# A change to a kernel

A Trainium2 kernel in raw Bass. Each change is traced through the code before it is run; then its result is given, and at the end why.

## The inputs

From the reference program:

~~~python
D_MODEL = 2048
BATCH = 1
SEQ = 256
DEPTH = 1
HEAD_DIM = 128
SB_HEADS = 8
DSA_HEADS = 8
IDX_HEADS = 16
IDX_DIM = 64
TOPK_MAX = 256
D_FF = 5632
CONV_WIDTH = 3
Q_BLOCK = 128
ROPE_THETA = 10000.0
NORM_EPS = 1e-6
N_MOD = 6
SB_WIDTH = SB_HEADS * HEAD_DIM
DSA_WIDTH = DSA_HEADS * HEAD_DIM
IDX_Q_WIDTH = IDX_HEADS * IDX_DIM
IN_SPLIT_SIZES = (SB_WIDTH, SB_WIDTH, SB_WIDTH, DSA_WIDTH, DSA_WIDTH, DSA_WIDTH,
                  IDX_Q_WIDTH, IDX_DIM, IDX_HEADS, D_MODEL, D_MODEL)
IN_WIDTH = 3 * SB_WIDTH + 3 * DSA_WIDTH + IDX_Q_WIDTH + IDX_DIM + IDX_HEADS + 2 * D_MODEL
N_META = 16
CONV_W = D_MODEL // 2
N_CONV_GROUPS = 16
CONV_K = 3
RWKV_W = D_MODEL // 2
HEAD_N = 64
N_RWKV_HEADS = RWKV_W // HEAD_N
DECAY_LORA = 96
AAA_LORA = 96
GATE_LORA = 256
FFN_K = 3
RMS_EPS = 1e-6
GN_EPS = 64e-5
DECAY_SCALE = math.exp(-0.5)
CONV_COLS = 3 * CONV_W
RWKV_COLS = 3 * RWKV_W + DECAY_LORA + AAA_LORA + GATE_LORA
IN_COLS = CONV_COLS + RWKV_COLS
def setup_inputs(seed=0):
    out = dict(first_inputs(seed))
    for name, value in second_inputs(seed + 1).items():
        if name != "x":
            out[name + "_2"] = value
    return out
def setup_inputs(seed=0):
    import zlib
    import numpy as np
    out = dict(_drawn_inputs(seed))
    spreads = {}
    factors = {'conv_b': 4.674,
     'w_decay_up_2': 8.0,
     'a_up_2': 3.4,
     'k_k_2': 8.0,
     'ln_x_w_2': 2.995,
     'ln_x_b_2': 7.735}
    for name, (base, spread) in spreads.items():
        noise = np.random.default_rng([zlib.crc32(name.encode()), seed]).standard_normal(out[name].shape)
        drawn = base * np.exp(spread * noise) if base else spread * noise
        out[name] = jnp.asarray(drawn.astype(out[name].dtype))
    for name, factor in factors.items():
        out[name] = (out[name] * factor).astype(out[name].dtype)
    return out
~~~

## The kernel

This version passes the check below. Parts that the changes do not touch are left out, as marked.

~~~python
import math
from contextlib import ExitStack
import numpy as np
import concourse.bass as bass
from concourse import mybir
F32 = mybir.dt.float32
F32R = mybir.dt.float32r
I32 = mybir.dt.int32
ACT = mybir.ActivationFunctionType
ALU = mybir.AluOpType
AX = mybir.AxisListType.X
P = 128
D = 2048
WORK = 18432
KD = D // P
T = 256
META = 16
NT = META + T
# ... lines 19 to 26 left out
SLOT = KH * UNIT
NSLOT = 4
LATE = 512
# ... lines 30 to 54 left out
KW = W // P
# ... lines 56 to 86 left out
    if phase in CROSSED and first(i) and u < 4:
# ... lines 88 to 90 left out
    return 2 if phase in CROSSED and first(i) and s == 0 else 2 * s + 1
# ... lines 92 to 98 left out
    count, before = [0] * NSLOT, {}
    for name, iters, units, slots, dmas in STREAM:
        before[name] = list(count)
# ... lines 102 to 105 left out
    count, before = 0, {}
    for name, iters, units, _, _ in STREAM:
        before[name] = count
# ... lines 109 to 152 left out
def build(nc, A, out):
    before, unit0 = landed_before(), units_before()
    with ExitStack() as ctx:
# ... lines 156 to 164 left out
        bank = ctx.enter_context(nc.psum_tensor("bank", [P, 8, 512], F32))
        ring = sb("ring", [P, NSLOT, SLOT])
        whi_at = cursor[0]
        whi = sb("whi", [P, 2, SLOT], F32R)
        wlo = sb("wlo", [P, 2, SLOT], F32R)
        res = sb("res", [P, KD, NT])
        hx_at = cursor[0]
        hx = sb("hx", [P, KD, 2, NT], F32R)
        hhi, hlo = hx[:, :, 0, :], hx[:, :, 1, :]
        hT = sb("hraw", [P, KD, 2, NT], at=hx_at)[:, :, 1, :]
# ... lines 175 to 182 left out
        consts = sb("consts", [P, cwidth])
# ... lines 184 to 191 left out
        rms = sb("rms", [P, NT], at=xs_at + 4 * 4 * NT)
# ... lines 193 to 206 left out
        work = sb("work", [P, WORK])
# ... lines 208 to 219 left out
        def carve(*shapes, of=None):
            at, views, whole = 0, [], work if of is None else of
# ... lines 222 to 236 left out
        def weights(slot, k, n):
            return ring[:, slot, 0:k * n].rearrange("p (k n) -> p k n", k=k)
        def parts(u, k, n):
            return tuple(w[:, u % 2, 0:k * n].rearrange("p (k n) -> p k n", k=k) for w in (whi, wlo))
        params_in, consts_in = sem("params_in"), sem("consts_in")
        x_loaded = sem("x_loaded")
        landed = [sem(f"landed{s}") for s in range(NSLOT)]
        hi_done, lo_done, used = sem("hi_done"), sem("lo_done"), sem("used")
        x_hi, x_lo = sem("x_hi"), sem("x_lo")
        tile_done = sem("tile_done")
        h_scaled, h_hi, h_lo, h_meta = sem("h_scaled"), sem("h_hi"), sem("h_lo"), sem("h_meta")
        y_hi, y_lo = sem("y_hi"), sem("y_lo")
        ada_used = sem("ada_used")
        late_landed = [sem(f"late_landed{n}") for n in range(NSLOT)]
# ... lines 251 to 253 left out
        rms_ready, gated, gates_spilled, gates_landed = (
            sem(n) for n in ("rms_ready", "gated", "gates_spilled", "gates_landed"))
# ... lines 256 to 259 left out
        squared, summed, rooted = (sem(n) for n in ("squared", "summed", "rooted"))
# ... lines 261 to 272 left out
        c_landed, c_ready = sem("c_landed"), sem("c_ready")
# ... lines 274 to 297 left out
        def multiplied(eng, phase, u, i):
            eng.wait_ge(used, twice(phase, u, i) + 2)
        def twice(phase, u, i):
            return i * (2 * PLAN[phase][2]) + 2 * (unit0[phase] + u)
        def half_of(t, u, h, n):
            return t[:, u % 2, h * SLOT // 2:(h * SLOT + n) // 2]
        def round_half(phase, u, i, h, n=SLOT):
            if h == 0:
                arrived(nc.scalar, phase, u, i)
# ... lines 307 to 320 stand in the diff
        def is_split(pe, phase, u, h, i):
            pe.wait_ge(lo_done, twice(phase, u, i) + (h + 1))
        KI_N = KH * 144
        def first_half_read(eng, phase):
            eng.wait_ge(used, twice(phase, PLAN[phase][2] - 1, PLAN[phase][1] - 1) + 1)
        def all_read(eng, phase):
            multiplied(eng, phase, PLAN[phase][2] - 1, PLAN[phase][1] - 1)
# ... lines 328 to 341 left out
        def round_x(phase, u, i, srcs):
            if isinstance(i, int) and i == 0 and u < 2:
                pass
            else:
                nc.scalar.wait_ge(used, twice(phase, u, i) - 2)
# ... lines 347 to 352 left out
        def rest_x(phase, u, i, srcs):
            nc.vector.wait_ge(x_hi, x_number(phase, u, i) + 1)
            at = 0
            for src in srcs:
                n = src.shape[-1]
                last = nc.vector.tensor_tensor(xlo[:, u % 2, at:at + n], src, xhi[:, u % 2, at:at + n].bitcast(F32), ALU.subtract)
                at += n
            last.then_inc(x_lo, 1)
        def threefold(out_ap, a, b, start, stop):
            kw = dict(skip_group_check=True)
            nc.tensor.matmul(out_ap, a[0], b[0], start=start, stop=False, **kw)
            nc.tensor.matmul(out_ap, a[0], b[1], start=False, stop=False, **kw)
            return nc.tensor.matmul(out_ap, a[1], b[0], start=False, stop=stop, **kw)
        def twofold(b, a, x, start, stop):
            kw = dict(skip_group_check=True)
# ... lines 368 to 378 left out
        mergedT = work[:, 4 * KW * T:6 * KW * T].rearrange("p (k t) -> p k t", k=KD)
# ... lines 380 to 382 left out
        kiT = lowT[:, 12, :]
        relu = lowT[:, 13:16, :].rearrange("p a t -> p (a t)")
        posf = lowT[:, 12, :]
        posi = lowT[:, 13, :].bitcast(I32)
        small = small[:, 0, :]
        c_all = work[:, 6 * KW * T - 5 * LATE:6 * KW * T - 5 * LATE + D]
        c_chunk = [work[:, WORK - 2 * LATE:WORK - LATE], work[:, WORK - LATE:WORK]]
        c_late = c_chunk + [consts[:, cw["past"][0]:cw["past"][0] + LATE], work[:, WORK - 3 * LATE:WORK - 2 * LATE]]
        yb_at = KW * T
        gate_a = work[:, 0:KD * T].rearrange("p (a t) -> p a t", a=KD)
        def ada_tile(u):
            return work[:, u % ADA_SLOTS * D:(u % ADA_SLOTS + 1) * D]
        wo_ring = work[:, 0:NSLOT * LATE].rearrange("p (a n) -> p a n", a=NSLOT)
        past, seen = const("past"), const("seen")
        assert UP_END <= WORK - 3 * LATE
        gates_at = 2 * 8 * T + KD * T + 2 * KD * T
        gates = work[:, gates_at:gates_at + 2 * T].rearrange("p (a t) -> p a t", a=2)
        assert gates_at + 4 * T <= WORK - 2 * LATE
        ropeA, ropeB = work[:, gates_at:gates_at + 2 * T], work[:, gates_at + 2 * T:gates_at + 4 * T]
# ... lines 402 to 416 left out
        tiles = work[:, 0:7 * KW * NT].rearrange("p (k t) -> p k t", k=7 * KW)
# ... lines 418 to 425 left out
        raM, bM, kM, vM = carve((8, 2, C), (8, C), (8, C), (8, C), of=ring[:, 0:2, :].rearrange("p a n -> p (a n)"))
        NMs = (NM0, NM1)
        NL_meta, TT_meta, G_meta = carve((8, P), (8, C), (8, C), of=ring[:, 2, :])
        NM_meta, = carve((8, C), of=ring[:, 3, :])
# ... lines 430 to 439 left out
        spare_const = consts[:, cw["past"][0]:cw["seen"][1]]
        per_token, per_token2 = spare_const[:, 0:NT], spare_const[:, NT:2 * NT]
        zt = bs
        halves_of_p = [slice(0, C), slice(C, P)]
# ... lines 444 to 458 left out
        def pairs_of(at, g):
            return slice(at + 2 * (g - 1), at + 2 * g)
# ... lines 461 to 472 left out
        def phase_end(eng, n, meet=True, stands_for=1):
            eng.drain().then_inc(phase_done, stands_for)
            if meet:
                eng.wait_ge(phase_done, 3 * n)
        @block.sync
        def _(sp):
# ... lines 479 to 506 stand in the diff
                    return lo_done, twice(name, u, i) + 2
                def body(i):
                    for u in range(per):
                        if first(i) and u < slots:
                            if free[u] is not None:
                                sp.wait_ge(*free[u])
                        else:
                            sp.wait_ge(*read(u - slots, i))
                        for dst, src in units(u, i):
                            sp.dma_start(dst, src).then_inc(landed[u % slots], 16)
                repeat(sp, count, body)
                for s in range(slots):
                    free[s] = read(per - slots + s, count - 1)
# ... lines 520 to 537 left out
            phase("sb", halves_of("sb", A["w_in"], lambda s: SB_OFF + s * W, UNIT))
            wv = feature_major(A["w_in"])
            def ki_units(u, i):
                w144, k = weights(u, KH, 144), slice(u * KH, (u + 1) * KH)
# ... lines 542 to 545 left out
            phase("qi", halves_of("qi", A["w_in"], lambda s: QI_OFF + s * UNIT, 0))
            phase("dsa", halves_of("dsa", A["w_in"], lambda s: DSA_OFF + s * W, UNIT))
            def merge_units(u, i):
                if u >= 2:
                    return half_unit(A["w_oab"], u, u, i * UNIT)
                return half_unit(A["w_in"], u, u, i * UNIT + (GATE_OFF + D))
            phase("merge", merge_units)
            phase("wo", row_units(A["w_oab"]))
            def up_units(name, w):
                return halves_of(name, w, lambda s: (s % 2) * F + (s // 2) * UNIT, 2 * UNIT)
            phase("up", up_units("up", A["w_up"]))
            phase("down", row_units(A["w_down"]))
            w2 = A["w_in_2"]
            phase("rkv", halves_of("rkv", w2, lambda s: RW_OFF + s * UNIT, W))
            def lora_units(u, i):
                k = slice((u % 2) * KH, (u % 2 + 1) * KH)
# ... lines 562 to 565 left out
            sp.wait_ge(*free[3])
            sp.dma_start(ring[0:LORA, 3, 0:W], A["w_decay_up_2"]).then_inc(lora_landed, 16)
            sp.dma_start(ring[0:LORA, 3, W:2 * W], A["a_up_2"]).then_inc(lora_landed, 16)
            phase("conv2", halves_of("conv2", w2, lambda s: s * W, UNIT))
            sp.wait_ge(loraup_tiles, 2 * KW)
            sp.wait_ge(w1_done, 1)
            sp.dma_start(weights(3, 2, W), feature_major(A["g_up_2"])).then_inc(lora_landed, 16)
            free[3] = (gate_tiles, KW)
            free[0] = free[1] = (tok_done, 4)
            free[2] = (y_done, 1)
            def mix_units(u, i):
                v = feature_major(A["w_out_2"])[:, 2 * u:2 * u + 2, :]
                return [(weights(u % NSLOT, 2, W), v[:, :, i * W:(i + 1) * W])]
            phase("mix2", mix_units)
            phase("up2", up_units("up2", A["w_gate_up_2"]))
            phase("down2", row_units(A["w_down_2"]))
            multiplied(sp, "up2", PLAN["up2"][2] - 1, PLAN["up2"][1] - 1)
            sp.dma_start(g_rows[:], A["g_rows"]).then_inc(params_in, 16)
            for b in range(8):
                t, q = b // 4, b % 4
                sp.wait_ge(tile_done, TOLD["result"] + b + 1)
                sp.dma_start(out[:, t, q * 512:(q + 1) * 512], weighed[:, b, :]).then_inc(stored, 16)
            sp.wait_ge(stored, 8 * 16)
        norms = {"act": 0, "pe": 0, "dve": 0}
# ... lines 590 to 593 left out
        def row_made(eng, b):
            if b in (5, 7):
                eng.wait_ge(used, twice("down2", PLAN["down2"][2] - 1, PLAN["down2"][1] - 1) + (b - 3) // 2)
            else:
                eng.wait_ge(f_done, 6 * (KF - 1) + (1, 2, 3, 4, 5, None, 6)[b])
        def square_tiles(n, ks, src, ready=None):
            for k in ks:
                if ready:
                    ready(k)
                squares_made["act"] += 1
                nc.scalar.activation(sq[:, k, 0:n], src(k), ACT.Square).then_inc(squared, 1)
        def load_root_table():
            n = norms["act"]
            nc.scalar.activation(root_table[:, n:n + 1], epsc[:, 0:1], ACT.Sqrt)
        def norm_root(act, n):
            norms["act"] += 1
            act.wait_ge(summed, norms["act"])
            nc.scalar.activation(rms[:, 0:n], bank[:, 0, 0:n], ACT.Sqrt, scale=1.0 / D, bias=epsc[:, 0:1]).then_inc(rooted, 1)
        def norm_pe(pe, n, free=None, free_squares=1, added=False):
            if free:
                pe.wait_ge(*free)
            made = squares_made["pe"]
            squares_made["pe"] += KD
            ks = [0] + list(range(KD // 2, KD)) if added else list(range(KD))
            for k in ks:
# ... lines 619 to 624 left out
        def root_of_groups(act, n, norm):
            width, _ = token_groups(n)
            norms["act"] += 1
            act.wait_ge(summed, 2 * norm)
            nc.scalar.activation(rms[:, 0:width], bank[:, 0, 0:width], ACT.Sqrt, scale=1.0 / D, bias=epsc[:, 0:1]).then_inc(rooted, 1)
        def sums_by_group(pe, n, free, free_squares=1, added=False):
            width, starts = token_groups(n)
            pe.wait_ge(*free)
            made = squares_made["pe"]
            squares_made["pe"] += KD
            ks = [0] + list(range(KD // 2, KD)) if added else list(range(KD))
            for k in ks:
                pe.wait_ge(squared, made + max(KD // 2 + 1 if added else free_squares, k + 1))
                for g, at in enumerate(starts):
                    last = nc.tensor.matmul(bank[32 * g:32 * g + 32, 0, 0:width], ones[:, 0:32], sq[:, k, at:at + width],
                                            start=k == 0, stop=k == KD - 1, skip_group_check=True)
            last.then_inc(summed, 1)
        def spread_groups(pe, n, norm):
            width, starts = token_groups(n)
            pe.wait_ge(rms_ready, norm + 1)
            for g, at in enumerate(starts):
                last = nc.tensor.matmul(bank[:, 7, at:at + width], const("ident")[:, 32 * g:32 * g + 1].to_broadcast([P, P]), rms[:, 0:width],
                                        start=True, stop=True, skip_group_check=True)
            last.then_inc(summed, 1)
        def inverse_of_groups(dve, n):
            width, _ = token_groups(n)
            norms["dve"] += 1
            dve.wait_ge(rooted, norms["dve"])
            nc.vector.reciprocal(rms[:, 0:width], rms[:, 0:width]).then_inc(rms_ready, 1)
        handed = {"act": 0, "dve": 0}
        def hand_act(n, shift=None, before_last=None, beside={}):
            m = handed["act"]
            handed["act"] += 1
            for k in range(KD):
# ... lines 659 to 663 left out
                if shift is None:
                    ins = nc.scalar.activation(hhi[:, k, 0:n], hT[:, k, 0:n], ACT.Copy)
                else:
                    ins = nc.scalar.activation(hhi[:, k, 0:n], hT[:, k, 0:n], ACT.Identity, bias=shift[:, k:k + 1])
                ins.then_inc(h_hi, 1)
        def hand_scaled(src, g, n, k):
            nc.vector.scalar_tensor_tensor(hT[:, k, 0:n], src[:, k, :], g[:, k:k + 1], bank[:, 7, 0:n], ALU.mult, ALU.mult)\
                .then_inc(h_scaled, 1)
        def hand_rest(n, shift, k):
            nc.vector.wait_ge(h_hi, KD * handed["dve"] + k + 1)
            nc.vector.scalar_tensor_tensor(hlo[:, k, 0:n], hT[:, k, 0:n], shift[:, k:k + 1],
                                           hhi[:, k, 0:n].bitcast(F32), ALU.add, ALU.subtract).then_inc(h_lo, 1)
        x1 = res[:, :, META:NT]
        h1 = (hhi[:, :, 0:T], hlo[:, :, 0:T])
        hx1 = hx[:, :, :, 0:T]
        @block.tensor
        def _(pe):
# ... lines 681 to 683 left out
            def keep_warm(b, count):
                for _ in range(count):
                    nc.tensor.matmul(bank[:, b, 0:T], ones[:], consts[:, 0:T], start=True, stop=True)
            def tile_handed(k):
                pe.wait_ge(h_lo, KD * (handed_on[0] - 1) + k + 1)
            def hand_over(quarter):
# ... lines 690 to 703 stand in the diff
            def halves(quarter, k=KH):
                return range(quarter % 2 * (k // 2), (quarter % 2 + 1) * (k // 2))
            def project(phase, n, i, token_major, dst, between=None):
                for quarter in range(4):
                    half = quarter // 2
                    if first(i) and n == 0 and quarter == 0 and phase == "sb":
                        pe.wait_ge(gated, 1)
                    is_split(pe, phase, 2 * n + half, quarter % 2, i)
                    w = parts(half, KH, UNIT)
                    for t in range(2):
                        tt = slice(t * P, (t + 1) * P)
                        for k in halves(quarter):
                            kk_ = half * KH + k
                            to, start, stop = bank[:, dst, t * T:(t + 1) * T], kk_ == 0 and t == 0, half == 1 and k == KH - 1
                            if token_major:
                                a, b = [x[:, kk_, tt] for x in h1], [x[:, k, :] for x in w]
                            else:
                                a, b = [x[:, k, tt] for x in w], [x[:, kk_, :] for x in h1]
                            last = threefold(to, a, b, start, stop)
                    last.then_inc(used, 1)
# ... lines 724 to 765 left out
            for quarter in range(4):
                half = quarter // 2
                is_split(pe, "ki", half, quarter % 2, 0)
                w = [half_of(x, half, quarter % 2, KI_N).rearrange("p (k n) -> p k n", k=KH // 2) for x in (whi, wlo)]
                tiles_in = [(k, quarter * (KH // 2) + k) for k in range(KH // 2)]
                for k, kk_ in tiles_in:
                    threefold(bank[:, 0, 0:T], [x[:, k, 0:P] for x in w], [x[:, kk_, :] for x in h1], kk_ == 0, kk_ == KD - 1)
                for k, kk_ in tiles_in:
                    last = threefold(bank[0:IDX_HEADS, 0, T:2 * T], [x[:, k, P:144] for x in w], [x[:, kk_, :] for x in h1],
                                     False, kk_ == KD - 1)
                last.then_inc(used, 1)
# ... lines 777 to 790 left out
            for s in range(4):
                pe.wait_ge(*qi_free[s])
                for quarter in range(4):
# ... lines 794 to 801 left out
                    last.then_inc(used, 1)
# ... lines 803 to 852 left out
            def merge(i):
# ... lines 854 to 857 left out
                for quarter in range(4):
# ... lines 859 to 866 left out
                    last.then_inc(used, 1)
# ... lines 868 to 871 left out
                for s, b in enumerate((OUT_A, OUT_B)):
# ... lines 873 to 875 left out
                    for h in range(2):
# ... lines 877 to 884 left out
                        last.then_inc(used, 1)
            repeat(pe, 8, merge)
            phase_end(pe, 6, meet=False, stands_for=4)
            def quarter_of_pair(phase, s, u, quarter, i, rhs, width, free, wide=False):
# ... lines 889 to 913 left out
                last.then_inc(used, 1)
# ... lines 915 to 919 left out
            def token_sums(n):
                pe.wait_ge(tok_squared, KD * n)
                cols = slice(0 if n == 1 else MIX_AT, NT)
                for k in range(KD):
                    part = slice(k % 4 * 32, k % 4 * 32 + 32)
                    last = nc.tensor.matmul(bank[part, 6, cols], ones[:, 0:32], tok_squares[:, k, cols], start=k < 4, stop=k >= KD - 4,
                                            skip_group_check=True)
# ... lines 927 to 974 left out
            def by_rows_to_tokens(phase, bank_free):
                _, count, per, _, _ = PLAN[phase]
                def body(i):
                    for u in range(per):
                        pe.wait_ge(x_lo, x_number(phase, u, i) + 1)
                        for t in range(2):
                            a = [xs[:, u % 2, n, t * P:(t + 1) * P] for n in range(2)]
                            for q in range(4):
# ... lines 983 to 988 left out
                                last.then_inc(used if t == 1 and q % 2 else f_done, 1)
                repeat(pe, count, body)
            def by_rows(phase, bank_free):
                _, count, per, _, _ = PLAN[phase]
                def body(i):
                    for u in range(per):
                        pe.wait_ge(x_lo, x_number(phase, u, i) + 1)
                        b = [xs[:, u % 2, n, 0:T] for n in range(2)]
                        for h in range(2):
# ... lines 998 to 1004 left out
                            last.then_inc(used, 1)
# ... lines 1006 to 1019 left out
            linear("up", lambda s: (hx1, T, True), free=lambda i, q: pe.wait_ge(joined, i * 8 + (q - 7)))
# ... lines 1021 to 1315 left out
            gup = ring[:, 3, 0:2 * W].rearrange("p (k n) -> p k n", k=2)
# ... lines 1317 to 1358 left out
            def mix(i):
                for u in range(8):
                    pe.wait_ge(x_lo, x_number("mix2", u, i) + 1)
                    w = parts(u, 2, W)
                    for k in range(2):
                        is_split(pe, "mix2", u, k, i)
                        for m in range(KW):
# ... lines 1366 to 1370 left out
                            last = threefold(bank[:, m, 0:NMIX], [x[:, k, m * P:(m + 1) * P] for x in w],
                                             [x[:, u % 2, k * NMIX:(k + 1) * NMIX] for x in (xhi, xlo)], u == 0 and k == 0,
                                             u == 7 and k == 1)
                        last.then_inc(used, 1)
# ... lines 1375 to 1387 left out
                if b // 2 % 2 == 0:
                    pe.wait_ge(gate_scaled, 40 + b // 4 * 2 + b % 2 + 1)
                else:
                    pe.wait_ge(joined, UP_TILES + 40 + b // 4 * 2 + b % 2 + 1)
            by_rows_to_tokens("down2", pair_read)
            phase_end(pe, 22, meet=False)
            phase_end(pe, 23)
# ... lines 1395 to 1407 stand in the diff
            def modulation(k):
                act.wait_ge(ada_used, 2 * k + 2)
                nc.scalar.activation(mod[:, 0, k:k + 1], mod[:, 0, k:k + 1], ACT.Identity, bias=param("b_ada", k))
                step(nc.scalar.activation(gain[:, 0, k:k + 1], mod[:, 1, k:k + 1], ACT.Identity, scale=param("g_mix", k),
                                          bias=mod[:, 2, k:k + 1]))
# ... lines 1413 to 1419 stand in the diff
                        nc.scalar.activation(c_chunk[n], c_all[:, n * LATE:(n + 1) * LATE], ACT.Copy).then_inc(c_ready, 1)
                act.wait_ge(h_scaled, k + 1)
                h_of = dict(scale=gain[:, 0, k:k + 1], bias=mod[:, 0, k:k + 1])
                nc.scalar.activation(hhi[:, k, 0:T], hT[:, k, 0:T], ACT.Identity, **h_of)
                nc.scalar.activation(hT[:, k, 0:T], hT[:, k, 0:T], ACT.Identity, **h_of).then_inc(h_hi, 1)
                if k + 1 < KD:
                    modulation(k + 1)
            handed["act"] += 1
            round_unit("sb", 0, 0)
            for q in range(2):
                act.wait_ge(used, twice("ga", KD - 1, 0) + q + 1)
                nc.scalar.activation(gate_a[:, q * KW:(q + 1) * KW, :].rearrange("p a t -> p (a t)"),
                                     bank[:, 4 * q:4 * q + 4, :].rearrange("p b t -> p (b t)"), ACT.Sigmoid).then_inc(gated, 1)
                if q == 0:
                    round_unit("sb", 1, 0)
# ... lines 1435 to 1456 left out
            def sb(i, last):
                if not first(i):
                    step.begin(i - 1, 2)
                round_unit("sb", 2, i)
                round_unit("sb", 3, i)
# ... lines 1462 to 1470 left out
                round_unit("sb", 4, i)
                round_unit("sb", 5, i)
# ... lines 1473 to 1479 left out
                ahead(round_unit, "sb", i, last)
# ... lines 1481 to 1491 left out
            ahead(round_unit, "ki", 0, True)
            sb_weights(4)
            for u in range(2, 8):
                round_unit("qi", u, 0)
                if u == 3:
                    attended(4, o_done, yaT)
            def head_relus(h0, h1):
                for h in range(h0, h1):
# ... lines 1500 to 1539 left out
            def merge(i, last):
                if first(i):
                    act.wait_ge(y_lo, 1)
                    for n in range(2, NCHUNK):
                        act.dma_start(c_late[n], A["c_rows"][:, n * LATE:(n + 1) * LATE]).then_inc(c_landed, 16)
# ... lines 1545 to 1549 left out
                if first(i):
                    act.wait_ge(c_landed, 48)
# ... lines 1552 to 1594 left out
            square_tiles(T, range(KD), lambda k: x1[:, k, :], lambda k: act.wait_ge(tile_done, TOLD["wo"] + k + 1))
            root_of_groups(act, T, 1)
            round_half("up", 1, 0, 1)
            act.dma_start(res[:, :, 0:META], A["metaT"]).then_inc(x_loaded, 16)
# ... lines 1599 to 1651 left out
            nc.scalar.activation(hhi[:, :, 0:META], hT[:, :, 0:META], ACT.Copy).then_inc(h_meta, 1)
            by_rows_act("down", lambda u, i: [tile(actT, i * 4 + u)], (acted, KF))
            phase_end(act, 10, meet=False)
            def hand_raw(ready, src, dst, g, then=None):
                for f in range(KD):
                    act.wait_ge(tile_done, ready + f + 1)
                    nc.scalar.activation(dst(hhi, f), src(f), ACT.Copy, scale=g[:, f:f + 1]).then_inc(h_hi, 1)
# ... lines 1659 to 1827 left out
            def mix(i, last):
# ... lines 1829 to 1834 left out
                for u in range(2, 8):
# ... lines 1836 to 1838 left out
                    round_unit("mix2", u, i)
                    if last and u == 4:
                        square_tiles(NMIX, range(KW), lambda k: mixT[:, k, MIX_AT:NT], lambda k: act.wait_ge(evac["mix2"], k + 1))
                if last:
                    load_root_table()
                    round_unit("up2", 0, 0)
                    round_half("up2", 1, 0, 0)
                else:
                    for u in range(2):
                        round_x("mix2", u, i + 1, src(u))
                        round_unit("mix2", u, i + 1)
            rotated(act, 2, mix)
            phase_end(act, 18, meet=False)
            square_tiles(NMIX, range(KW, KD), lambda k: mixT[:, k, MIX_AT:NT], lambda k: act.wait_ge(evac["mix2"], k + 1))
            root_of_groups(act, NMIX, 2)
            round_half("up2", 1, 0, 1)
            phase_end(act, 19, meet=False)
            hand_raw(TOLD["mixed"], lambda f: with_halo(res, f), with_halo, param("g_pre_ffn"))
# ... lines 1857 to 1878 left out
            for b in range(8):
# ... lines 1880 to 1882 left out
                if b % 4 == 3:
                    act.wait_ge(f_squared, b + 1)
                    step(nc.scalar.activation(f_squares[:, 0, 0:4], f_sums[:, 4 * t:4 * t + 4], ACT.Copy, accum_out=f_means[:, t:t + 1]))
                    nc.scalar.activation(f_means[:, t:t + 1], f_means[:, t:t + 1], ACT.Sqrt, scale=1.0 / D, bias=epsc[:, 0:1])\
                        .then_inc(rooted, 1)
            phase_end(act, 23)
        @block.vector
        def _(dve):
# ... lines 1891 to 1916 left out
            def ada_sum(u):
                dve.wait_ge(ada_landed[u % ADA_SLOTS], 16 * (u // ADA_SLOTS + 1))
                row = ada_tile(u)
                nc.vector.scalar_tensor_tensor(row, row, 1.0, c_all, ALU.mult, ALU.mult,
                                               accum_out=mod[:, u % 2, u // 2:u // 2 + 1]).then_inc(ada_used, 1)
            def scale_tile(k):
                nc.vector.tensor_tensor(hT[:, k, 0:T], x1[:, k, :], rms[:, 0:T], ALU.mult).then_inc(h_scaled, 1)
            ada_sum(0)
# ... lines 1925 to 1946 stand in the diff
            rest_unit("sb", 1, 0)
            dve.wait_ge(consts_in, 32)
            phase_end(dve, 1, meet=False)
            phase_end(dve, 2, meet=False)
            turn(0)
            turn(1)
            dve.wait_ge(c_ready, 3)
            def late_sum(before, j, c, cs, at, ring_=late_ring):
                n = j % NSLOT
                dve.wait_ge(late_landed[n], before * (16 // NSLOT) + 16 * (j // NSLOT + 1))
# ... lines 1957 to 1985 left out
            def sb_differences(i):
                for e in range(2):
                    dve.wait_ge(s_done, i * 2 + (e - 1))
                    nc.vector.tensor_tensor(s_b[:, e, :], s_a[:, e, :], bank[:, 6 + e, 0:384], ALU.subtract)\
# ... lines 1990 to 2144 left out
            nc.vector.tensor_tensor(yas[:, :, 1, :], yaT, yas[:, :, 0, :].bitcast(F32), ALU.subtract).then_inc(y_lo, 1)
            def y_rest(h):
                ks = slice(h * KW // 2, (h + 1) * KW // 2)
                dve.wait_ge(y_hi, 2 + h)
                nc.vector.tensor_tensor(ybs[:, ks, 1, :], ybT[:, ks, :], ybs[:, ks, 0, :].bitcast(F32), ALU.subtract).then_inc(y_lo, 1)
# ... lines 2150 to 2214 left out
            def add_gated(phase, gate):
                for f in range(KD):
# ... lines 2217 to 2220 left out
                    nc.vector.scalar_tensor_tensor(x1[:, f, :], bank[:, f // 2, (f % 2) * T:(f % 2 + 1) * T], gate[:, f:f + 1],
                                                   x1[:, f, :], ALU.mult, ALU.add).then_inc(tile_done, 1)
# ... lines 2223 to 2233 left out
            for at in range(KD + 2):
# ... lines 2235 to 2242 left out
                if at in (9, 10, 11, 14):
                    rest_half("up", *{9: (1, 0, 0), 10: (1, 0, 1), 11: (2, 0, 0), 14: (2, 0, 1)}[at])
            handed["dve"] += 1
            phase_end(dve, 8, meet=False)
            def linear_dve(phase, read, inverses=None, then=None, beside=None):
                _, count, per, _, _ = PLAN[phase]
                def body(i, last):
# ... lines 2250 to 2261 left out
                    for s in range(2 if crossed else 0, per // 2):
                        if s == 2 and first(i) and phase == "up2":
                            for quarter in range(4):
                                dve.wait_ge(res_turned, 2 * quarter + 2)
                                take_turned(quarter, 1, nc.vector.tensor_copy).then_inc(turned_back, 1)
                                rest_half(phase, 6 + quarter // 2, i, quarter % 2)
# ... lines 2268 to 2318 left out
            dve.wait_ge(late_used, 4 * LATE_ROWS + NCHUNK * KD)
            late_total(LATE_ROWS, LATE_ROWS + KD)
            step(nc.vector.tensor_scalar(mod[:, 5, :], mod[:, 5, :], 1.0, None, ALU.add))
            phase_end(dve, 9, meet=False)
            gf, gp, gm = param("g_final"), param("g_pre_mix"), param("g_pre_ffn")
            nc.vector.tensor_tensor(twice_scaled[:], gf, gp, ALU.mult)
            nc.vector.tensor_tensor(gf_squared[:], gf, gf, ALU.mult)
# ... lines 2326 to 2332 stand in the diff
            nc.vector.tensor_tensor(hlo[:, :, 0:META], hT[:, :, 0:META], hhi[:, :, 0:META].bitcast(F32), ALU.subtract)
            by_rows_dve("down", lambda u, i: [tile(actT, i * 4 + u)])
            def rest_raw(src, dst, g, k):
                dve.wait_ge(h_hi, KD * handed["dve"] + k + 1)
                nc.vector.scalar_tensor_tensor(dst(hlo, k), src(k), g[:, k:k + 1], dst(hhi, k).bitcast(F32),
                                               ALU.mult, ALU.subtract).then_inc(h_lo, 1)
            def behind_halo(x, f):
# ... lines 2340 to 2342 left out
            for at in range(KD + 3):
                if at == 0:
                    first_half_read(dve, "down")
                if at == KW:
                    rest_half("rkv", 1, 0, 0)
                    all_read(dve, "down")
                if at < KD:
                    nc.vector.scalar_tensor_tensor(x1[:, at, :], bank[:, at // 2, (at % 2) * T:(at % 2 + 1) * T], mod[:, 5, at:at + 1],
                                                   x1[:, at, :], ALU.mult, ALU.add).then_inc(tile_done, 1)
                if at >= 3:
                    rest_raw(lambda f: x1[:, f, :], behind_halo, twice_scaled, at - 3)
                if at == KW + 3:
                    rest_half("rkv", 1, 0, 1)
# ... lines 2356 to 2359 left out
            def token_inverses(n):
                dve.wait_ge(tok_taken, 3 if n == 1 else 6)
                cols = slice(0 if n == 1 else MIX_AT, NT)
                step(nc.vector.reciprocal(per_token[:, cols], per_token[:, cols]))
                if n == 1:
# ... lines 2365 to 2369 left out
                    step(nc.vector.reciprocal(second, second))
# ... lines 2371 to 2389 left out
            def norm_first(k0, k1):
                for k in range(k0, k1):
                    nc.vector.scalar_tensor_tensor(x1[:, k, :], x1[:, k, :], param("g_final", k), first_inverse, ALU.mult, ALU.mult)\
# ... lines 2393 to 2411 left out
            def beside_conv2(k):
# ... lines 2413 to 2416 left out
                elif k < 4:
                    half = slice(4 * (k - 2), 4 * (k - 1))
# ... lines 2419 to 2424 left out
                elif k == 8:
                    dve.wait_ge(kk_rooted, 1)
                    nc.vector.reciprocal(per_head, per_head).then_inc(kk_inverse, 1)
# ... lines 2428 to 2434 left out
                elif k == 20:
# ... lines 2436 to 2440 left out
                    nc.vector.tensor_tensor(lw[:, :, 0:META], cums[:, :, 0:META], lw[:, :, 0:META], ALU.subtract).then_inc(cum_done, 1)
# ... lines 2442 to 2585 left out
            dve.wait_ge(lo_done, twice("conv2", 5, 3) + 2)
# ... lines 2587 to 2674 left out
            nc.vector.reciprocal(y_heads, y_heads).then_inc(kk_inverse, 1)
# ... lines 2676 to 2714 left out
            def add_mixed(at):
# ... lines 2716 to 2719 left out
                if 0 <= k < KD:
                    step.wait()
                    nc.vector.tensor_tensor(res[:, k, MIX_AT:NT], res[:, k, MIX_AT:NT], mixT[:, k, MIX_AT:NT], ALU.add).then_inc(tile_done, 1)
# ... lines 2723 to 2773 left out
            def inverse(t):
                dve.wait_ge(rooted, norms["dve"] + t + 1)
# ... lines 2776 to 2798 left out
        def _(pool):
            pool.wait_ge(phase_done, 3 * 2)
            def late_loads(before, count, row, starts=False, ring_=late_ring):
                for j in range(count):
                    if not starts or j >= NSLOT:
                        pool.wait_ge(late_used, before + (j + 1 - NSLOT))
# ... lines 2805 to 2807 left out
                    nc.gpsimd.dma_start(ring_[:, j % NSLOT:j % NSLOT + 1, :], v[:, :, c * LATE:(c + 1) * LATE])\
                        .then_inc(late_landed[j % NSLOT], 16)
# ... lines 2810 to 2817 left out
            pool.wait_ge(consts_in, 32)
# ... lines 2819 to 2823 left out
            pool.wait_ge(lo_done, twice("conv2", 3, 3) + 2)
# ... lines 2825 to 2827 left out
            pool.wait_ge(lo_done, twice("conv2", 4, 3) + 2)
            nc.gpsimd.memset(vM, 0.0).then_inc(zeroed, 1)
            for g in range(NG):
                for l in range(levels(g)):
# ... lines 2832 to 2834 left out
                    if n == 1:
                        pool.wait_ge(used, twice("conv2", 5, 3) + 2)
# ... lines 2837 to 2917 left out
~~~

## The check

Each version is built for the chip and then run in the instruction-level simulator with its race detector on. The run must end, and the outputs must be finite and agree with the reference within bounds. A version can fail by a data race, a semaphore race, a deadlock, NaN or inf, wrong values, a read of memory that it has not written, or a refusal by the build. The simulator fills memory that was never written with NaN and refuses most reads of bytes that still belong to an earlier tile. The race detector takes semaphore waits and drains, with what follows from them, as order. Queue order serves between TensorE's matmuls and transposes, except in the row-tile case below; on another engine it does not order a compute instruction's write after an earlier compute instruction's read, whatever the distance. It also counts as data races, when nothing orders them, two engines on one PSUM bank and 32-partition quadrant, reads included; two matmuls from different row tiles of one tiling mode into one bank and quadrant; and two Pool instructions in which different Q7 cores both read or both write the same 16 partitions, the cores being counted from each operand's start partition. A wait on an engine's compute instruction covers its earlier compute instructions. Most reads of SBUF or PSUM bytes last written under another tensor's name are refused, padding included.

## Change 1, to the kernel above

~~~diff
--- before.py
+++ after.py
@@ -307,14 +307,14 @@
             if unit0[phase] or u >= 2 or not isinstance(i, int) or i:
                 nc.scalar.wait_ge(used, twice(phase, u, i) + (h - 3))
             nc.scalar.activation(half_of(whi, u, h, n), ring[:, u % PLAN[phase][3], h * n // 2:(h + 1) * n // 2], ACT.Copy)\
-                .then_inc(hi_done, 1)
+                .then_inc(hi_done, 2 if phase == "ga" else 1)
         def round_unit(phase, u, i, n=SLOT):
             for h in range(2):
                 round_half(phase, u, i, h, n)
         def rest_half(phase, u, i, h, n=SLOT):
             nc.vector.wait_ge(hi_done, twice(phase, u, i) + (h + 1))
             nc.vector.tensor_tensor(half_of(wlo, u, h, n), ring[:, u % PLAN[phase][3], h * n // 2:(h + 1) * n // 2],
-                                    half_of(whi, u, h, n).bitcast(F32), ALU.subtract).then_inc(lo_done, 1)
+                                    half_of(whi, u, h, n).bitcast(F32), ALU.subtract).then_inc(lo_done, 2 if phase == "ga" else 1)
         def rest_unit(phase, u, i, n=SLOT):
             for h in range(2):
                 rest_half(phase, u, i, h, n)
@@ -479,28 +479,31 @@
             def ada_row(u):
                 f = u % 2 * KD + u // 2
                 return feature_major(A["w_ada_turned"])[:, f:f + 1, :]
-            sp.dma_start(c_all, A["c_rows"]).then_inc(c_landed, 16)
+            def load_x(half):
+                ks = slice(half * KW, (half + 1) * KW)
+                sp.dma_start(res[:, ks, META:NT], A["xT"][:, ks, :]).then_inc(x_loaded, 16)
             def load_ada(u):
                 if u >= ADA_SLOTS:
                     sp.wait_ge(ada_used, u - ADA_SLOTS + 1)
                 sp.dma_start(ada_tile(u).unsqueeze(1), ada_row(u)).then_inc(ada_landed[u % ADA_SLOTS], 16)
+            load_x(0)
+            sp.dma_start(c_all, A["c_rows"]).then_inc(c_landed, 16)
             load_ada(0)
+            load_x(1)
             load_ada(1)
-            sp.dma_start(res[:, :, META:NT], A["xT"]).then_inc(x_loaded, 16)
             sp.dma_start(params[:], A["params"]).then_inc(params_in, 16)
             for k in range(KD):
                 if k >= NSLOT:
-                    sp.wait_ge(lo_done, twice("ga", k - NSLOT, 0) + 2)
+                    sp.wait_ge(used, twice("ga", k - NSLOT, 0) + 2)
                 sp.dma_start(weights(k % NSLOT, 1, D), feature_major(A["w_in"])[:, k:k + 1, GATE_OFF:GATE_OFF + D])\
                     .then_inc(landed[k % NSLOT], 16)
                 for u in (2 * k + 2, 2 * k + 3):
                     if u < 2 * KD:
                         load_ada(u)
-                if k == 4:
-                    sp.dma_start(consts[:], A["consts"]).then_inc(consts_in, 16)
+            sp.dma_start(consts[:], A["consts"]).then_inc(consts_in, 16)
             sp.wait_ge(ada_used, 2 * KD)
             sp.dma_start(posi, A["pos"]).then_inc(consts_in, 16)
-            free = [(lo_done, twice("ga", KD - NSLOT + s, 0) + 2) for s in range(NSLOT)]
+            free = [(used, twice("ga", KD - NSLOT + s, 0) + 2) for s in range(NSLOT)]
             def phase(name, units):
                 _, count, per, slots, _ = PLAN[name]
                 def read(u, i):
@@ -690,14 +693,16 @@
                 pe.wait_ge(h_lo, KD * (handed_on[0] - 1) + (quarter + 1) * (KD // 4))
             handed_on[0] += 1
             for k in range(KD):
-                for h in range(2):
-                    is_split(pe, "ga", k, h, 0)
-                    if h == 0:
-                        tile_handed(k)
-                    for m in range(h * KW, (h + 1) * KW):
-                        last = threefold(bank[:, m // 2, (m % 2) * T:(m % 2 + 1) * T], [x[:, k % 2, m * P:(m + 1) * P] for x in (whi, wlo)],
-                                         [x[:, k, :] for x in h1], k == 0 and m % 2 == 0, False)
-                    last.then_inc(used, 1)
+                is_split(pe, "ga", k, 0, 0)
+                tile_handed(k)
+                for m in range(KW):
+                    last = threefold(bank[:, m // 2, (m % 2) * T:(m % 2 + 1) * T], [x[:, k % 2, m * P:(m + 1) * P] for x in (whi, wlo)],
+                                     [x[:, k, :] for x in h1], k == 0 and m % 2 == 0, False)
+                last.then_inc(used, 1)
+                for m in range(KW, KD):
+                    last = nc.tensor.matmul(bank[:, m // 2, (m % 2) * T:(m % 2 + 1) * T], ring[:, k % NSLOT, m * P:(m + 1) * P],
+                                            hT[:, k, 0:T], start=k == 0 and m % 2 == 0, stop=False, skip_group_check=True)
+                last.then_inc(used, 1)
             pe.wait_ge(consts_in, 32)
             phase_end(pe, 1, meet=False)
             phase_end(pe, 2, meet=False)
@@ -1395,13 +1400,15 @@
         @block.scalar
         def _(act):
             step = Steps(act, act_step)
+            act.wait_ge(x_loaded, 16)
+            square_tiles(T, range(KW), lambda k: x1[:, k, :])
             act.wait_ge(c_landed, 16)
             nc.scalar.activation(c_all, c_all, ACT.Silu).then_inc(c_ready, 1)
             act.wait_ge(ones_set, 1)
-            act.wait_ge(x_loaded, 16)
             load_root_table()
-            square_tiles(T, range(KD), lambda k: x1[:, k, :])
-            round_unit("ga", 0, 0)
+            act.wait_ge(x_loaded, 32)
+            square_tiles(T, range(KW, KD), lambda k: x1[:, k, :])
+            round_half("ga", 0, 0, 0)
             norm_root(act, T)
             act.wait_ge(params_in, 16)
             act.wait_ge(rms_ready, 1)
@@ -1413,7 +1420,7 @@
             modulation(0)
             for k in range(KD):
                 if k:
-                    round_unit("ga", k, 0)
+                    round_half("ga", k, 0, 0)
                 if k == 2:
                     act.wait_ge(c_ready, 1)
                     for n in range(2):
@@ -1925,22 +1932,20 @@
             ada_sum(1)
             dve.wait_ge(params_in, 16)
             nc.vector.scalar_tensor_tensor(mod[:, 2, :], param("b_ada", KD, 2 * KD), 1.0, param("g_mix"), ALU.add, ALU.mult)
+            norms["dve"] += 1
+            dve.wait_ge(rooted, norms["dve"])
+            nc.vector.reciprocal(rms[:, 0:T], rms[:, 0:T]).then_inc(rms_ready, 1)
+            dve.wait_ge(rms_ready, 1)
             for k in range(KD):
-                if k + 1 < KD:
+                if 0 < k < KD - 1:
                     ada_sum(2 * k + 2)
-                if k:
-                    scale_tile(k)
-                rest_unit("ga", k, 0)
-                if k == 0:
-                    norms["dve"] += 1
-                    dve.wait_ge(rooted, norms["dve"])
-                    nc.vector.reciprocal(rms[:, 0:T], rms[:, 0:T]).then_inc(rms_ready, 1)
-                    ada_sum(3)
-                    dve.wait_ge(rms_ready, 1)
-                    scale_tile(0)
+                scale_tile(k)
+                rest_half("ga", k, 0, 0)
                 dve.wait_ge(h_hi, k + 1)
                 nc.vector.tensor_tensor(hlo[:, k, 0:T], hT[:, k, 0:T], hhi[:, k, 0:T].bitcast(F32), ALU.subtract).then_inc(h_lo, 1)
-                if 0 < k < KD - 1:
+                if k == 0:
+                    ada_sum(2)
+                if k < KD - 1:
                     ada_sum(2 * k + 3)
             handed["dve"] += 1
             rest_unit("sb", 0, 0)
@@ -2326,7 +2331,7 @@
             lo = pw["mu_rkv"][0]
             nc.vector.tensor_scalar(omu[:], params[:, lo:lo + 28], -1.0, 1.0, ALU.mult, ALU.add)
             nc.vector.tensor_scalar(omka[:], param("k_a"), -1.0, 1.0, ALU.mult, ALU.add)
-            dve.wait_ge(x_loaded, 32)
+            dve.wait_ge(x_loaded, 48)
             meta_gain = gp.unsqueeze(2).to_broadcast([P, KD, META])
             nc.vector.tensor_tensor(hT[:, :, 0:META], res[:, :, 0:META], meta_gain, ALU.mult).then_inc(h_scaled, 1)
             dve.wait_ge(h_meta, 1)
~~~

### Trace

1. The diff, in order.
   - `round_half`, `rest_half`: for `ga`, `hi_done` and `lo_done` rise by 2 instead of 1.
   - Sync: the x load becomes two DMAs on `x_loaded`. The ring refill and `free` wait on `used`. The consts load moves after the loop.
   - PE: the second half of each `ga` unit becomes one matmul per tile from `ring` and `hT`.
   - ACT: squares of tiles 0-7 come after `x_loaded` 16, tiles 8-15 after 32. Only half 0 of `ga` is rounded.
   - DVE: the reciprocal comes first, `ada_sum` is reordered, and only half 0 is subtracted.
   - DVE later: the meta wait goes from 32 to 48.

2. Counts of `hi_done` and `lo_done`. Unit k gives one increment of 2. For k=0, `rest_half` waits for `hi_done` 1 and the value becomes 2; `is_split` waits for `lo_done` 1. For k=7 both wait for 15 and find 16. For k=15 both wait for 31 and find 32. The `sb` phase starts at 32 as before. One increment alone crosses each threshold, so the counts stand.

3. Reuse of `whi` and `wlo`. For k=2, `used, twice + (h - 3)` is 4-3 = 1, the first increment of unit 0, issued after its last matmul from `whi` and `wlo`. For k=15 it is 27, the first increment of unit 13. The second group no longer reads these buffers. DVE writes `wlo` after `hi_done`, which follows that wait. Closed.

4. Ring. Does PE see landed bytes in the upper half of a slot? PE waits `lo_done`, DVE had waited `hi_done`, and `round_half` with h=0 calls `arrived`. That chain covers the whole unit. The refill at k=4 waits for `used` 2, after both matmul groups of unit 0; at k=15 it waits for 24, unit 11. The ACT and DVE reads precede those matmuls. Closed.

5. Can the new order of `ada_sum` deadlock? Sums 0 and 1 come before the loop, 2 and 3 in k=0, 4 and 5 in k=1, 30 and 31 in k=14, none in k=15: 32 in all. ACT's `modulation(1)` wants 4, which follows h_lo of tile 0, and `h_hi` 1 is issued before that modulation. `ADA_SLOTS` is left out. If it is four, sync at k=3 loads 8 and 9 and waits for `ada_used` 5 and 6, both from DVE's k=1, whose ring slot 1 is already requested. The refill at k=4 then wants `used` 2, from unit 0 alone. No cycle shows.

6. The late consts load. The first PE, DVE and Pool uses printed wait for `consts_in` 32. The loop's matmuls use no consts in the printed lines. Both DMAs are needed for 32, so moving one changes no threshold.

7. The x loads. Sync now issues, with no wait between them:
   `load_x(0)`, the `c_all` load, `load_ada(0)`, `load_x(1)`.
   `load_ada(0)` waits only if `u >= ADA_SLOTS`, which is false for 0. Each x DMA has `.then_inc(x_loaded, 16)`, over tiles 0-7 and 8-15. ACT begins with `act.wait_ge(x_loaded, 16)` and then squares `x1[:, 0..7, :]`.
   Can an increment of the second DMA meet that wait? The DMA page of the Trainium skill says that each participating engine adds its own +1 and that two DMAs in flight on one semaphore let the later one's completions fill the count before the earlier has landed. It also says that completion is not FIFO per issuing engine. With nine increments of `load_x(0)` and seven of `load_x(1)`, the value is 16 while parts of tiles 0-7 are missing. Nothing makes sync hold `load_x(1)` until ACT has passed the wait. The two DMAs between them are on other semaphores and are not waited for. So different increments can meet the first wait. Sharing a queue does not close this.

8. The other multi-DMA semaphores near it. The wait for `x_loaded` 32 needs both halves, and `x_loaded` 48 comes after the meta DMA, which ACT issues after its 32 wait. `consts_in` is waited for at the full 32. Only the wait for 16 is exposed. The old version had a single x DMA behind its wait for 16.

9. The new PE operand `hT[:, k, 0:T]`. The storage is `hT = sb("hraw", ..., at=hx_at)[:, :, 1, :]` and `hlo = hx[:, :, 1, :]`: the same bytes under two names. DVE writes `hlo[:, k, 0:T] = hT - hhi` under `hx`, then increments `h_lo`. PE runs `tile_handed(k)`, which waits for `h_lo` k+1, before its matmuls. So at k=0 the added matmul reads, as `hraw`, bytes last written as `hx`, and they hold the low remainder rather than h. The check refuses that read; were it allowed, half the gate columns would be wrong. This is certain on every schedule, but at a later point than the wait of step 7.

10. Squares and DVE root. `square_tiles` for 0-7 and 8-15 gives 16 increments of `squared` in k order, which is what the `k + 1` waits of the sums want. DVE's `reciprocal` waits for `rooted`, and ACT reaches `norm_root` after the `ga` half 0 rounding, which needs only the ring load. ACT's later wait for `rms_ready` 1 is met by DVE with no dependence on `ada_sum(2)`. Closed. PSUM accumulation in the second group keeps `start` only on the first write of each bank, as before: m=8 opens bank 4 at k=0, m=9 shares it without `start`.

11. Ranking. Two faults remain: the ambiguous `x_loaded` 16 wait, and the PE read of `hT` after its bytes became `hlo`. The first is ACT's first instruction with both DMAs issued at the start of sync's stream, and its unordered increments exist whatever the schedule. The second is reached only after norm, modulation and hand-over of tile 0. The forecast is that the semaphore race is reported first, with the refused read as the fault behind it.

Verdict before the run: it fails with a semaphore race (chance of passing: 2 in 100).

### Result

The version failed with a semaphore race.

~~~text
SemaphoreRace: Activation (I-12320) waits for semaphore $102 x_loaded >= 16, which can be met by SP (I-85) (incremented it to 16) and also by SP (I-88) (incremented it to 32): on hardware the wait may pass after either.
~~~

## Trying a fix

Step 7 found it: Activation's wait for x_loaded >= 16 can be met by SP (I-85), reaching 16, or SP (I-88), reaching 32; these are load_x(0) and load_x(1). SP must wait between them. Step 9's read of hT, overwritten as hlo, is mended too.

~~~diff
--- before.py
+++ after.py
@@ -490,4 +490,5 @@
             sp.dma_start(c_all, A["c_rows"]).then_inc(c_landed, 16)
             load_ada(0)
+            sp.wait_ge(x_loaded, 16)
             load_x(1)
             load_ada(1)
@@ -701,6 +702,8 @@
                 last.then_inc(used, 1)
                 for m in range(KW, KD):
-                    last = nc.tensor.matmul(bank[:, m // 2, (m % 2) * T:(m % 2 + 1) * T], ring[:, k % NSLOT, m * P:(m + 1) * P],
-                                            hT[:, k, 0:T], start=k == 0 and m % 2 == 0, stop=False, skip_group_check=True)
+                    for n, x in enumerate(h1):
+                        last = nc.tensor.matmul(bank[:, m // 2, (m % 2) * T:(m % 2 + 1) * T], ring[:, k % NSLOT, m * P:(m + 1) * P],
+                                                x[:, k, :].bitcast(F32), start=k == 0 and m % 2 == 0 and n == 0, stop=False,
+                                                skip_group_check=True)
                 last.then_inc(used, 1)
             pe.wait_ge(consts_in, 32)
~~~

Sync issues load_x(1) only after load_x(0) has brought x_loaded to 16, so the later increments are ordered after those the first wait counts. No semaphore is added and no threshold moves. The added PE products read both parts of h under hx after h_lo, with one start per bank. The remaining risk is a left-out wait or a refusal of the bitcast operand; that seems modest. Chance of passing: 80 in 100.

The patched version passed the check.

The patched version passes, but was not run on a chip. It cures the race: `load_x(1)` is issued after the first 16. "SP must wait between them" goes too far: ACT waiting for `x_loaded` 32 before any squares, in place of its wait for 16, would need no wait on SP. The wait also holds `load_ada(1)` and the later loads, and the two x loads no longer overlap. The `hT` hunk, not tested alone, turns one matmul per upper tile into two.

## Why change 1 failed

The DMA page of the Trainium skill gives the rule that decides the case: a DMA's completion increments come one by one from its engines, and two DMAs in flight on one semaphore can fill each other's count. Before the change, a single x load stood behind ACT's wait for 16, and ACT issued the meta load after it.

A chip could be harmed too: the squares could read rows that have not landed.

The trace in hindsight. The forecast was right, and step 7 decided it. Recounting the thresholds and ring waits bears out steps 2, 3 and 4, and the 32 `ada_sum` calls of step 5 are counted rightly. The rest of step 5 rests on a guess, "If it is four". Step 6 rests partly on left-out lines: `keep_warm` reads `consts`, and none of its calls is printed. Step 10 takes the "`k + 1` waits of the sums" from `sums_by_group`, while the first norm's `norm_pe` loop is left out. The patched version keeps all of these parts and ran clean.

Step 9's second fault, the PE read of `hT` after `hlo` took its bytes, was never reported, because the race came first. The patched version reads both parts of `h1` instead, so its pass shows that the replacement is accepted and right within the bounds, not what the check would have said of the old read.

To carry over. When one DMA is split into two on the same semaphore, check every wait below the combined total: unless the second is issued only after that wait has passed, or after the first's full count has arrived, a wait for 16 does not show that the first has landed, even from one issuing engine.
